# A change to a kernel

A Trainium2 kernel in raw Bass. Each change is traced through the code before it is run; then its result is given, and at the end why.

## The inputs

From the reference program:

~~~python
D_MODEL = 1024
BATCH = 1
SEQ = 512
DEPTH = 1
PLE_DIM = 256
HEAD_DIM = 64
D_CONF = 3 * D_MODEL // 8
D_SHORT = 3 * D_MODEL // 8
D_POOL = D_MODEL - D_CONF - D_SHORT
D_IN = 2 * D_CONF + 3 * D_SHORT + D_POOL
IN_SPLITS = tuple(int(v) for v in np.cumsum([D_CONF, D_CONF, D_SHORT, D_SHORT, D_SHORT]))
CONF_KERNEL = 31
SHORT_KERNEL = 3
POOL_WINDOWS = (2, 4, 8, 16)
N_POOL_GROUPS = len(POOL_WINDOWS)
POOL_GROUP = D_POOL // N_POOL_GROUPS
N_EXPERTS = 32
TOP_K = 4
D_EXPERT = D_MODEL
SWIGLU_LIMIT = 7.0
SWIGLU_ALPHA = 1.702
MOE_BLOCK = 128
LN_EPS = 1e-5
DEEPNORM_ALPHA = float((2 * DEPTH) ** 0.25)
DEEPNORM_BETA = float((8 * DEPTH) ** -0.25)
CTX_LEN = 256
GRID_W = 64
CHUNK = 64
EPS = 1e-6
A_HEADS = 8
A_DK = 128
A_DV = 128
A_CONV = 3
B_HEADS = 8
B_DK = 128
B_DV = 128
P_HEADS = 8
P_NKEYS = 128
P_EXPERTS = P_NKEYS * P_NKEYS
P_TOPK = 16
P_DQ = 128
P_BLOCK = 128
A_QKV = A_HEADS * (2 * A_DK + A_DV)
A_GATE = A_HEADS * A_DV
A_AB = 4 * A_HEADS
def setup_inputs(seed=0):
    out = dict(first_inputs(seed))
    for name, value in second_inputs(seed + 1).items():
        if name != "x":
            out[name + "_2"] = value
    return out
def setup_inputs(seed=0):
    import zlib
    import numpy as np
    out = dict(_drawn_inputs(seed))
    spreads = {}
    factors = {'conv_a_b': 3.426,
     'ln_a_b': 4.742,
     'router_b': 3.22,
     'b_gate_up': 8.0,
     'b_down': 6.585,
     'ln2_b': 2.712,
     'ctx_2': 6.857,
     'c_ctx_2': 8.0,
     'b_ada_2': 4.49,
     'norm1_w_2': 8.0,
     'a_log_2': 3.041,
     'gdn_norm_w_2': 8.0,
     'lb_logits_2': 8.0,
     'hg_norm_w_2': 8.0,
     'norm2_w_2': 8.0,
     'w_query_2': 8.0,
     'sub_keys_2': 8.0,
     'expert_u_2': 8.0,
     'expert_v_2': 8.0,
     'final_norm_w_2': 2.96}
    for name, (base, spread) in spreads.items():
        noise = np.random.default_rng([zlib.crc32(name.encode()), seed]).standard_normal(out[name].shape)
        drawn = base * np.exp(spread * noise) if base else spread * noise
        out[name] = __import__('jax').numpy.asarray(drawn.astype(out[name].dtype))
    for name, factor in factors.items():
        out[name] = (out[name] * factor).astype(out[name].dtype)
    return out
~~~

## The kernel

This version passes the check below. Parts that the changes do not touch are left out, as marked.

~~~python
from contextlib import ExitStack
import concourse.bass as bass
import numpy as np
from concourse import mybir
F32 = mybir.dt.float32
F32R = mybir.dt.float32r
U32 = mybir.dt.uint32
I32 = mybir.dt.int32
ACT = mybir.ActivationFunctionType
ALU = mybir.AluOpType
AX = mybir.AxisListType
P = 128
D = 1024
DC = D // P
SEQ = 512
TT = SEQ // P
CTX = 256
# ... lines 18 to 20 left out
class Order:
    def __init__(self, eng, sem):
        self.eng, self.sem = eng, sem
        self.base, self.i, self.per, self.n = 0, 0, 0, 0
    def now(self):
        return self.base + self.i * self.per + self.n
# ... lines 27 to 34 left out
        o.base, o.n = o.base + o.n, 0
# ... lines 36 to 49 left out
        o.base, o.i, o.per, o.n = o.base + n * o.per, 0, 0, 0
# ... lines 51 to 61 left out
class Scope:
    def __init__(self, nc, phase):
        self.nc, self.phase, self.ctx, self.sems = nc, phase, ExitStack(), []
    def __enter__(self):
        self.ctx.__enter__()
        return self
    def __exit__(self, *args):
        self.ctx.__exit__(*args)
        self.nc.clear_and_free_semaphores(self.sems)
        self.nc.all_engine_barrier()
    def sb(self, name, shape, dt=F32):
        return self.ctx.enter_context(self.nc.sbuf_tensor(f"{self.phase}_{name}", shape, dt))
    def ps(self, name, shape):
        return self.ctx.enter_context(self.nc.psum_tensor(f"{self.phase}_{name}", shape, F32))
    def sem(self, name):
        self.sems.append(self.nc.alloc_semaphore(f"{self.phase}_{name}"))
        return self.sems[-1]
    def block(self):
        return self.ctx.enter_context(self.nc.Block())
def at_first(i):
    return isinstance(i, int) and i == 0
class Projection:
    SLOTS = 4
    def __init__(self, s, name, w, first, tiles, moving, psum, split=False, follows=None, before=None):
        self.w, self.first, self.tiles = w, first, tiles
        self.chunks = w.shape[2]
        self.moving, self.psum = moving, psum
        self.follows = follows
        shared = follows or before
        self.slots = shared.slots if shared else s.sb(name + "_w", [P, self.SLOTS, self.chunks, P])
        self.split = split
        if split:
            if follows:
                self.high, self.low = follows.high, follows.low
            else:
                self.high, self.low = (s.sb(f"{name}_w_{part}", [P, self.SLOTS, self.chunks, P], F32R) for part in ("high", "low"))
            self.high_made, self.low_made = s.sem(name + "_w_high_made"), s.sem(name + "_w_low_made")
        self.loaded = [s.sem(f"{name}_w_loaded{n}") for n in range(self.SLOTS)]
        self.products = s.sem(name + "_products")
        self.taken = s.sem(name + "_taken")
        assert tiles % self.SLOTS == 0
# ... lines 103 to 108 left out
    def loads(self, eng, after=None, begun=False, then=None):
# ... lines 110 to 173 left out
class Marks:
    def __init__(self, sem, names):
        self.sem, self.names, self.done, self.waited = sem, names, 0, {}
        assert len(set(names)) == len(names)
# ... lines 178 to 186 left out
class Steps:
    def __init__(self, sem, names):
        self.sem, self.names, self.at = sem, names, 0
        assert len(set(names)) == len(names)
    def mark(self, name, ins):
        assert self.names[self.at] == name, (self.names[self.at], name)
        self.at = (self.at + 1) % len(self.names)
# ... lines 194 to 203 left out
EXPERTS = 32
CONF, SHORT, POOLD = 384, 384, 256
TAPS_A, TAPS_B = 31, 3
CT = CONF // P
WINDOWS = (2, 4, 8, 16)
Z_TILES = (2 * CONF + 3 * SHORT + POOLD) // P
ADA_COLS, ADA_FIRST, ADA_ALL = 512, 4, 12
class Modulation:
    def __init__(self, s, w, blocks, bank, turn, silu_c, mod, b_ada, two, ready):
        self.w, self.blocks, self.bank, self.turn, self.ready = w, blocks, bank, turn, ready
        self.silu_c, self.mod, self.b_ada, self.two = silu_c, mod, b_ada, two
        self.slots = [s.sb(f"ada_w{n}", [P, DC, ADA_COLS]) for n in range(2)]
        self.rows = s.sb("ada_rows", [2, len(blocks), ADA_COLS])
        self.loaded = [s.sem(f"ada_w_loaded{n}") for n in range(2)]
        self.products, self.taken, self.turned, self.added = (s.sem(f"ada_{n}") for n in ("products", "taken", "turned", "added"))
    def load(self, sp, i):
        need(sp, self.products, i - 1)
        sp.dma_start(self.slots[i % 2][:], self.w[self.blocks[i]]).then_inc(self.loaded[i % 2], 16)
    def multiply(self, pe, i):
        pe.wait_ge(self.ready, 1)
        pe.wait_ge(self.loaded[i % 2], 16 * (i // 2 + 1))
# ... lines 225 to 228 left out
    def take(self, act, i):
        act.wait_ge(self.products, i + 1)
        act.activation(self.rows[:, i], self.bank[0:2, :], ACT.Copy).then_inc(self.taken, 1)
    def turn_all(self, pe):
        pe.wait_ge(self.taken, len(self.blocks))
        for i in range(len(self.blocks)):
            for j in range(ADA_COLS // P):
                n = i * ADA_COLS // P + j
                last = pe.transpose(self.turn[:, 2 * n:2 * n + 2], self.rows[:, i, j * P:(j + 1) * P], self.two[0:2, :])
        last.then_inc(self.turned, 1)
    def add(self, v):
        n = len(self.blocks) * ADA_COLS // P
# ... lines 241 to 264 stand in the diff
        pw = s.sb("pw", [P, 2, P])
        pscale = s.sb("pscale", [P, 2])
# ... lines 267 to 273 stand in the diff
        mod = s.sb("mod", [P, ADA_FIRST * 4, 2])
        b_ada = s.sb("b_ada", [P, ADA_FIRST * 4])
# ... lines 276 to 279 left out
        res = z_first[:, 0:DC]
        tpad = upad[:, :, TAPS_A - TAPS_B:]
# ... lines 282 to 290 stand in the diff
        block = s.block()
        SMALL = 15
        IN, LN_A = len(ORDER), CT
        at = {}
        @block.vector
        def _(v):
            o = Order(v, dve)
            tapped = [0] * CT
            body = slice(16, 16 + SEQ)
# ... lines 300 to 306 left out
            def tap(c, j):
                v.wait_ge(dve, tapped[c])
                if j:
                    ins = v.scalar_tensor_tensor(conv[:, c], upad[:, c, j:j + SEQ], wa[:, c, j:j + 1], conv[:, c], ALU.mult, ALU.add)
# ... lines 311 to 388 left out
            v.wait_ge(mean_1, 1)
# ... lines 390 to 392 left out
            v.wait_ge(rooted_1, 2)
            at["scaled1"] = o.now()
            for c in range(DC):
                o.mark(v.scalar_tensor_tensor(res[:, c], res[:, c], ln1[:, 0, c:c + 1], stat[:], ALU.mult, ALU.mult))
            ada.add(v)
        @block.sync
        def _(sp):
# ... lines 400 to 403 left out
            for c in range(DC):
                sp.dma_start(xT[:, c], d["xT"][c * P:(c + 1) * P]).then_inc(x_loaded, 16)
# ... lines 406 to 409 left out
            for n in range(DC):
                need(sp, w_low_made, n - SLOTS + 1)
                sp.dma_start(w_out[:, n % SLOTS], d["w_out"][n]).then_inc(out_loaded[n % SLOTS], 16)
# ... lines 413 to 425 stand in the diff
                             (colsa[:, 0], d["conv_a_b"]), (colsa[:, 1], d["ln_a_g"]), (colsa[:, 2], d["ln_a_b"]),
                             (pscale[:], d["pool_scale"]), (ln1[:, 0], d["ln1_g"]), (ln1[:, 1], d["ln1_b"]),
# ... lines 428 to 432 left out
            pool.memset(ones_a[:], 1.0 / CONF).then_inc(zeroed, 1)
            pool.memset(ones_d[:], 1.0 / D).then_inc(zeroed, 1)
            pool.memset(eps[:], LN_EPS).then_inc(zeroed, 1)
            pool.memset(two[:], 0.0).then_inc(zeroed, 1)
            pool.iota(inv[:], [[0, 4], [1, 16]], base=1, channel_multiplier=0,
                      allow_small_or_imprecise_dtypes=True).then_inc(ramp, 1)
            pool.wait_ge(zeroed, 7)
            for g in range(4):
                lo = 64 * (g % 2)
                pool.dma_start(pw[lo:lo + 64, g // 2, lo:lo + 64], d["pool_w"][g]).then_inc(loads, 16)
# ... lines 443 to 445 left out
            pool.affine_select(out=two[:], in_=two[:], compare_op=ALU.not_equal, fill=1.0, base=0,
                               pattern=[[-1, 2]], channel_multiplier=1).then_inc(zeroed, 1)
# ... lines 448 to 508 left out
        def _(act):
# ... lines 510 to 544 left out
            for c in range(CT):
                act.wait_ge(dve, at["normed"] + c + 1)
                act.activation(y[:, c], conv[:, c], ACT.Silu, scale=colsa[:, 1, c:c + 1],
                               bias=colsa[:, 2, c:c + 1]).then_inc(gated_a, 1)
                act.wait_ge(gated_a, c + 1)
                high_y(DC - CT + c)
# ... lines 551 to 554 left out
            act.wait_ge(y_low_made, DC)
            for c in range(DC):
                act.wait_ge(dve, at["centred1"] + c + 1)
                act.activation(y[:, c], res[:, c], ACT.Square).then_inc(squared_1, 1)
            ada.take(act, 2)
            act.preload_act_table_set(LOG_EXP)
            act.wait_ge(var_1, 1)
            root(bank[3][:], rooted_1)
            ada.take(act, 3)
            for c in range(DC):
                act.wait_ge(dve, at["scaled1"] + c + 1)
                act.activation(y[:, c], res[:, c], ACT.Identity, bias=ln1[:, 1, c:c + 1]).then_inc(normed_1, 1)
CT_ROWS = CTX // P
TOP = 4
# ... lines 569 to 586 stand in the diff
        lo_base = s.sb("lo_base", [P, EXPERTS])
        blocks = s.sb("blocks", [P, SPILL])
# ... lines 589 to 608 left out
        table = s.sb("table", [P, SPILL + 1], I32)
        swap = [s.ps(f"swap{n}", [P, 512]) for n in range(2)]
# ... lines 611 to 617 stand in the diff
        exped, dve = s.sem("exponentials"), s.sem("dve_steps")
        gate_done, proj_done, gate_sig, ple_taken = (s.sem(n) for n in ("gate_done", "proj_done", "gate_sig", "ple_taken"))
        scattered, stored, stored2 = s.sem("rows_scattered"), s.sem("small_stored"), s.sem("rest_stored")
        ctx_rows, ctx_sq, ctxT = s.sb("context_rows", [P, CT_ROWS, D]), s.sb("context_sq", [P, D]), s.sb("contextT", [P, DC, CTX])
        ctx_sum, ctx_root = s.sb("context_sum", [P, CT_ROWS]), s.sb("context_root", [P, CT_ROWS])
        ctx_mod, ctx_scale, w1 = s.sb("context_mod", [P, 2 * DC, 2]), s.sb("context_scale", [P, DC]), s.sb("w1", [P, DC])
        ctx_loaded, ctx_squared, ctx_rooted, ctx_steps, ctx_turned, ctx_stored = (s.sem("context_" + n) for n in (
            "loaded", "squared", "rooted", "steps", "turned", "stored"))
        block = s.block()
        at = {}
# ... lines 628 to 634 stand in the diff
                o.mark(v.tensor_tensor(logits[:, t], lbank[:, t], rb[:], ALU.add))
            v.wait_ge(dve, o.now())
            for t in range(TT):
                o.mark(v.max(top[:, t], logits[:, t]))
            v.wait_ge(dve, o.now())
# ... lines 640 to 642 left out
            v.wait_ge(dve, o.now())
            at["top"] = o.now()
# ... lines 645 to 648 left out
            v.wait_ge(dve, o.now())
            for t in range(TT):
                o.mark(v.tensor_reduce(picked[:, t], hot[:, t].rearrange("p k e -> p e k"), AX.X, ALU.add))
            at["picked"] = o.now()
# ... lines 653 to 655 left out
            v.wait_ge(dve, o.now())
# ... lines 657 to 666 left out
            v.wait_ge(dve, o.now())
# ... lines 668 to 671 left out
            v.wait_ge(dve, o.now())
            for t in range(TT):
                o.mark(v.tensor_reduce(dest[:, t], pick[:, t], AX.X, ALU.add))
            v.wait_ge(dve, o.now())
            o.link(v.tensor_copy(desti[:], dest[:]))
            at["dest"] = o.now()
            for b in range(SPILL):
                o.mark(v.tensor_scalar(below[:, b], spill_end[:], blocks[:, b:b + 1], None, ALU.is_le))
            v.wait_ge(dve, o.now())
# ... lines 681 to 683 left out
            v.wait_ge(dve, o.now())
            o.link(v.tensor_copy(table[:], tablef[:]))
            v.wait_ge(exped, TT)
            o.link(v.reciprocal(esum[:], esum[:]))
            for t in range(TT):
# ... lines 689 to 694 stand in the diff
                v.tensor_scalar(ctx_scale[:], ctx_mod[:, DC:2 * DC, 1], 1.0, None, ALU.add).then_inc(ctx_steps, 1)
                v.wait_ge(ctx_squared, CT_ROWS)
                v.tensor_scalar(ctx_root[:], ctx_sum[:], 1.0 / D, RMS_EPS, ALU.mult, ALU.add).then_inc(ctx_steps, 1)
                v.wait_ge(ctx_steps, 2)
                v.tensor_tensor(ctx_scale[:], ctx_scale[:], w1[:], ALU.mult).then_inc(ctx_steps, 1)
            def norm_context():
                v.wait_ge(ctx_rooted, 1)
                v.reciprocal(ctx_root[:], ctx_root[:]).then_inc(ctx_steps, 1)
                v.wait_ge(ctx_steps, 4)
                for r in range(CT_ROWS):
                    v.tensor_scalar(ctx_rows[:, r], ctx_rows[:, r], ctx_root[:, r:r + 1], None, ALU.mult).then_inc(ctx_steps, 1)
            def take_context(q):
                v.wait_ge(ctx_turned, q + 1)
                for c in (2 * q, 2 * q + 1):
                    v.tensor_scalar(ctxT[:, c], swap[q % 2][:, c % 2 * CTX:(c % 2 + 1) * CTX], ctx_scale[:, c:c + 1], ctx_mod[:, c, 1:2],
                                    ALU.mult, ALU.add).then_inc(ctx_steps, 1)
            for n in range(2 * TT):
                t, half = n // 2, slice(n % 2 * 512, n % 2 * 512 + 512)
# ... lines 713 to 719 left out
                v.wait_ge(proj_done, n + 1)
                v.tensor_tensor(rest[:, t, half], psig[:, n % 2], pbank[n % 2][:], ALU.mult).then_inc(ple_taken, 1)
# ... lines 722 to 750 stand in the diff
            pool.memset(before[:], 1.0).then_inc(consts, 1)
            pool.memset(ones[:], 1.0).then_inc(built, 1)
            pool.iota(lane[:], [[1, EXPERTS]], base=0, channel_multiplier=0,
                      allow_small_or_imprecise_dtypes=True).then_inc(built, 1)
            pool.iota(lo_base[:], [[P, EXPERTS]], base=0, channel_multiplier=0,
                      allow_small_or_imprecise_dtypes=True).then_inc(built, 1)
            pool.iota(blocks[:], [[1, SPILL]], base=0, channel_multiplier=0,
                      allow_small_or_imprecise_dtypes=True).then_inc(built, 1)
            pool.wait_ge(consts, 2)
            pool.affine_select(out=ident[:], in_=ident[:], compare_op=ALU.not_equal, fill=1.0, base=0,
# ... lines 761 to 766 stand in the diff
                for k in range(TOP):
                    pool.indirect_dma_start(out=d["rows"], out_offset=bass.IndirectOffsetOnAxis(ap=desti[:, t, k:k + 1], axis=0),
                                            in_=htok[:, t, :], in_offset=None).then_inc(scattered, 16)
# ... lines 770 to 777 stand in the diff
            last.then_inc(logit_done, 1)
            pe.wait_ge(consts, 4)
            for n in range(2 * TT):
                need(pe, htok_copied, n - 1)
                for c in range(4):
                    last = pe.transpose(swap[n % 2][:, c * P:(c + 1) * P],
                                        hT[:, n % 2 * 4 + c, n // 2 * P:(n // 2 + 1) * P], ident[:])
                last.then_inc(swapped, 1)
            pe.wait_ge(dve, at["picked"])
            pe.wait_ge(built, 4)
# ... lines 788 to 794 left out
            def turn_context(q):
                pe.wait_ge(ctx_steps, 4 + CT_ROWS + max(2 * q - 2, 0))
# ... lines 797 to 801 left out
            pe.wait_ge(wp_loaded, 32)
            pe.wait_ge(wg_loaded, 16)
            for n in range(2 * TT):
                t, half = n // 2, slice(n % 2 * 512, n % 2 * 512 + 512)
# ... lines 806 to 816 left out
        def _(act):
# ... lines 818 to 821 left out
            for t in range(TT):
                act.activation(egate[:, t], top[:, t, 0:TOP], ACT.Exp, bias=negmax[:, t:t + 1],
                               accum_out=esum[:, t:t + 1]).then_inc(exped, 1)
            for n in range(2 * TT):
                if n == 1:
                    act.wait_ge(ctx_loaded, 48)
                    for r in range(CT_ROWS):
                        need(act, ctx_squared, r)
                        act.activation(ctx_sq[:], ctx_rows[:, r], ACT.Square, accum_out=ctx_sum[:, r:r + 1]).then_inc(ctx_squared, 1)
                if n == 2:
                    act.wait_ge(ctx_steps, 3)
                    act.activation(ctx_root[:], ctx_root[:], ACT.Sqrt).then_inc(ctx_rooted, 1)
                act.wait_ge(gate_done, n + 1)
                need(act, ple_taken, n - 1)
                act.activation(psig[:, n % 2], gbank[n % 2][:], ACT.Sigmoid).then_inc(gate_sig, 1)
# ... lines 837 to 867 stand in the diff
        a_swaps, a_high, a_low = s.sem("act_transposed"), s.sem("act_high_made"), s.sem("act_low_made")
# ... lines 869 to 877 stand in the diff
        later = lambda i: not isinstance(i, int) or i > 0
        def spill(eng, body):
            eng.wait_ge(table_loaded, 16)
# ... lines 881 to 891 left out
        def _(sp):
            def load_rows(i):
                need(sp, x_swaps, 2 * i)
                sp.dma_start(rows[:], d["rows"][bass.ds(i * P, P), :]).then_inc(rows_loaded, 16)
            def load_gu(i, e, j):
                need(sp, gu_low, 8 * i + (j - 3))
                sp.dma_start(raw[:, gu_slot[j]], d["w_gate_up"][e, j]).then_inc(loaded[gu_slot[j]], 16)
            def store(i):
                sp.wait_ge(y_taken, 2 * (i + 1))
# ... lines 901 to 907 stand in the diff
                if not isinstance(i, int):
                    store(i - 2)
# ... lines 910 to 919 left out
                store(i)
            spill(sp, more)
# ... lines 922 to 934 stand in the diff
            def body(i):
                if not later(i):
                    pool.wait_ge(bias_cut, 4)
# ... lines 938 to 947 left out
        def _(pe):
            def swap_rows(i):
                pe.wait_ge(rows_loaded, 16 * (i + 1))
                for q in range(2):
                    need(pe, a_low, 2 * (i - 1) + q)
                    for c in range(4):
                        last = pe.transpose(swap[q][:, c * P:(c + 1) * P], rows[:, (4 * q + c) * P:(4 * q + c + 1) * P], ident[:])
# ... lines 955 to 970 left out
            def gate_up(i, j):
                h = j // 4
                pe.wait_ge(gu_low, 8 * i + (j + 1))
                for c in range(2):
                    last = passes(gu[h], 2 * (j % 4) + c, slice(c * D, (c + 1) * D), high[:, gu_slot[j]], low[:, gu_slot[j]], xh, xl,
# ... lines 976 to 986 left out
            def down_unit(i, j):
                pe.wait_ge(dn_low, 4 * i + (j + 1))
                pe.wait_ge(a_low, 2 * i + (j // 2 + 1))
                for c in range(2):
# ... lines 991 to 997 stand in the diff
                    pe.wait_ge(bias_cut, 2)
# ... lines 999 to 1002 left out
                if later(i):
                    swap_act(i - 1, 1)
                gate_up(i, 3)
                if later(i):
                    for j in (2, 3):
                        down_unit(i - 1, j)
                else:
                    pe.wait_ge(bias_cut, 4)
# ... lines 1011 to 1042 left out
        def _(act):
            def cut_gu(i, j):
                act.wait_ge(loaded[gu_slot[j]], 16 * (2 * i + (j // 4 + 1)))
                need(act, gu_used, 8 * i + (j - 3))
                act.activation(high[:, gu_slot[j]], raw[:, gu_slot[j]], ACT.Copy).then_inc(gu_high, 1)
            def cut_down(i, j):
                act.wait_ge(loaded[dn_slot[j]], 16 * (2 * i + (j // 2 + 1)))
                need(act, dn_used, 4 * i + (j - 1))
                act.activation(high[:, dn_slot[j]], raw[:, dn_slot[j]], ACT.Copy).then_inc(dn_high, 1)
# ... lines 1052 to 1063 left out
            def take_y(i):
                act.wait_ge(dn_used, 4 * (i + 1))
# ... lines 1066 to 1078 stand in the diff
                    cut_gu(i, j)
                    if not later(i) and j == 1:
                        act.wait_ge(bias_cut, 2)
                        act.activation(other_cols(bias[:]), other_cols(staged), ACT.Copy).then_inc(bias_cut, 1)
                if later(i):
# ... lines 1084 to 1089 left out
                if later(i):
# ... lines 1091 to 1122 left out
        def _(v):
# ... lines 1124 to 1126 left out
            def row_for_down(i, e):
                need(v, dn_used, 4 * (i - 1) + 1)
                v.tensor_scalar(row_dn[:], full[:], sel[:, bass.ds(e, 1)], None, ALU.mult).then_inc(dn_row, 1)
            def low_gu(i, j):
                v.wait_ge(gu_high, 8 * i + (j + 1))
                slot = gu_slot[j]
                v.tensor_tensor(low[:, slot], raw[:, slot], high[:, slot].bitcast(F32), ALU.subtract).then_inc(gu_low, 1)
            def low_down(i, j):
                v.wait_ge(dn_high, 4 * i + (j + 1))
                slot = dn_slot[j]
                v.tensor_tensor(low[:, slot], raw[:, slot], high[:, slot].bitcast(F32), ALU.subtract).then_inc(dn_low, 1)
            def low_rows(i):
                for q in range(2):
                    v.wait_ge(x_high, 2 * i + (q + 1))
                    part = slice(4 * q, 4 * q + 4)
                    v.tensor_tensor(xl[:, part], swap[q][:].rearrange("p (c n) -> p c n", n=P), xh[:, part].bitcast(F32),
                                    ALU.subtract).then_inc(x_low, 1)
            def low_act(i, h):
                v.wait_ge(a_high, 2 * i + (h + 1))
                part = slice(4 * h, 4 * h + 4)
# ... lines 1147 to 1152 left out
            def finish(i, h):
                v.wait_ge(up_made, 2 * i + (h + 1))
# ... lines 1155 to 1170 stand in the diff
                    low_gu(i, j)
                    if not later(i) and j == 1:
                        low_bias(other_cols, 3)
                if later(i):
# ... lines 1175 to 1220 left out
TOK = SEQ + CTX
# ... lines 1222 to 1226 left out
def input_phase(nc, d):
    EARLY = 8
    tok, ctx = slice(0, SEQ), slice(SEQ, TOK)
    with Scope(nc, "zin") as s:
        hic, loc = (s.sb(f"context_{part}", [P, DC, CTX], F32R) for part in ("high", "low"))
        hT = s.sb("hT", [P, DC, TOK])
        xT = s.sb("xT", [P, DC, SEQ])
        sq = s.sb("sq", [P, 2, SEQ])
# ... lines 1235 to 1242 left out
        ident, ones = s.sb("ident", [P, P]), s.sb("ones", [P, P])
# ... lines 1244 to 1247 left out
        mod, scale = s.sb("mod", [P, 2 * DC, 2]), s.sb("scale", [P, DC, 2])
# ... lines 1249 to 1251 left out
        late, b_ada = s.sb("late_mod", [P, 4 * DC]), s.sb("b_ada", [P, 4 * DC])
# ... lines 1253 to 1259 left out
        both = Projection(s, "both", d["w_in_2"], EARLY, BOTH - EARLY, lambda c: [(hi[:, c], lo[:, c]), (hic[:, c], loc[:, c])],
                          [[b[0][:], b[1][:]] for b in bank], split=True, follows=parts)
        only = Projection(s, "only", d["w_in_2"], BOTH, ONLY, lambda c: [(hi[:, c], lo[:, c])], [[b[0][:]] for b in bank],
                          split=True, follows=both)
# ... lines 1264 to 1266 left out
        hi, lo = (s.sb(f"hT_{part}", [P, DC, SEQ], F32R) for part in ("high", "low"))
# ... lines 1268 to 1274 left out
        made, dve, rooted, scale_made = (s.sem(n) for n in ("made", "dve_steps", "rooted", "scale_made"))
# ... lines 1276 to 1290 left out
        at = {}
        @block.sync
        def _(sp):
            rest = d["rest"].rearrange("(t p) c -> p t c", p=P)
# ... lines 1295 to 1354 left out
        def _(pool):
# ... lines 1356 to 1359 left out
            pool.affine_select(out=ident[:], in_=ident[:], compare_op=ALU.not_equal, fill=1.0, base=0,
                               pattern=[[-1, P]], channel_multiplier=1).then_inc(made, 1)
# ... lines 1362 to 1548 left out
NB = TOK // P
NBX = SEQ // P
PADDED = SEQ + CTX + 4
WIDE = PADDED - 2
# ... lines 1553 to 1562 left out
def delta_phase(nc, d):
# ... lines 1564 to 1568 left out
    with Scope(nc, "gdn") as s:
        zq, zk, zv, zg = (s.sb(n, [P, w]) for n, w in (("zq", SEQ + 2), ("zk", PADDED), ("zv", PADDED), ("zg", SEQ)))
        cq, ck, cv = (s.sb(n, [P, w]) for n, w in (("cq", SEQ), ("ck", WIDE), ("cv", WIDE)))
        sq, sk, sv = (s.sb(n, [P, w]) for n, w in (("sq", SEQ), ("sk", WIDE), ("sv", WIDE)))
# ... lines 1573 to 1582 left out
        vn, rest = s.sb("vn", [P, NB, 2, P]), s.sb("rest", [P, 2, P])
# ... lines 1584 to 1590 left out
        ident, ones = s.sb("ident", [P, P]), s.sb("ones", [P, P])
        seen = [s.sb(f"seen{r}", [P, P]) for r in dirs]
# ... lines 1593 to 1599 left out
        rows = grow[0]
# ... lines 1601 to 1607 left out
        loaded = {n: s.sem(f"{n}_loaded") for n in ("q", "k", "v", "g", "grow")}
        small, made, stored, pre_v, pre_a, pre_t, grow_stored = (s.sem(n) for n in (
            "small_loaded", "made", "stored", "setup_dve", "setup_act", "setup_pe", "grow_stored"))
# ... lines 1611 to 1640 left out
        half = lambda r: slice(r * NB, (r + 1) * NB)
# ... lines 1642 to 1706 left out
        def _(pool):
# ... lines 1708 to 1714 left out
            pool.affine_select(out=ident[:], in_=ident[:], compare_op=ALU.not_equal, fill=1.0, base=0,
                               pattern=[[-1, P]], channel_multiplier=1).then_inc(made, 1)
            for r, sign in enumerate((1, -1)):
                pool.affine_select(out=seen[r][:], in_=seen[r][:], compare_op=ALU.is_ge, fill=0.0, base=0,
                                   pattern=[[sign, P]], channel_multiplier=-sign).then_inc(made, 1)
                pool.affine_select(out=hide[r][:], in_=hide[r][:], compare_op=ALU.is_gt, fill=BIG, base=0,
                                   pattern=[[-sign, P]], channel_multiplier=sign).then_inc(made, 1)
                pool.affine_select(out=hidet[r][:], in_=hidet[r][:], compare_op=ALU.is_ge, fill=-BIG, base=0,
                                   pattern=[[sign, P]], channel_multiplier=-sign).then_inc(made, 1)
# ... lines 1724 to 2063 left out
        def _(ve):
# ... lines 2065 to 2089 left out
            def conv(h, n, j):
# ... lines 2091 to 2292 left out
CHUNK = 64
# ... lines 2294 to 2297 left out
def scan_phase(nc, d):
# ... lines 2299 to 2305 left out
    with Scope(nc, "gla") as s:
# ... lines 2307 to 2318 left out
        sq, inv = (s.sb(n, [P, SEQ]) for n in ("sq", "inv"))
# ... lines 2320 to 2323 left out
        ident, ones = s.sb("ident", [P, P]), s.sb("ones", [P, P])
# ... lines 2325 to 2341 left out
        loaded = {n: s.sem(f"{n}_loaded") for n in ("f0", "f1", "i", "q", "g")}
        small, made, stored, lbs = s.sem("small_loaded"), s.sem("made"), s.sem("stored"), s.sem("bounds")
# ... lines 2344 to 2551 left out
        def _(pe):
# ... lines 2553 to 2583 left out
            def updates(h, r):
# ... lines 2585 to 2591 left out
                for n in range(2):
                    if n:
                        TS.after(pe, f"kv0_{x}", h)
                    for c in sorted(chunks[r][:-1])[(n + r) % 2::2]:
                        half = slice(c % 2 * CHUNK, c % 2 * CHUNK + CHUNK)
# ... lines 2597 to 2764 left out
def merge_phase(nc, d, th, tl, tok, ring, begun):
    TILES, SLOTS = 3 * DC, 4
    with Scope(nc, "merge") as s:
        mh, ml = (s.sb(n, [P, DC, SEQ], F32R) for n in ("oa_high", "oa_low"))
        mg, x2, x3 = s.sb("mg", [P, 2 * DC, SEQ]), s.sb("x2", [P, DC, SEQ]), s.sb("x3", [P, DC, SEQ])
        raw, high, low_part = ring
        part = s.sb("part", [P, 2, SEQ])
        sq = s.sb("sq", [P, 2, SEQ])
        root = s.sb("root", [P, SEQ])
        last_t = s.sb("last_t", [P, DC, P])
        mod, w2, scale = s.sb("mod", [P, 4 * DC]), s.sb("w2", [P, DC]), s.sb("scale", [P, DC])
        ones, ident, eps = s.sb("ones", [P, P]), s.sb("ident", [P, P]), s.sb("eps", [P, 1])
# ... lines 2777 to 2878 left out
        def _(pool):
# ... lines 2880 to 2883 left out
            pool.affine_select(out=ident[:], in_=ident[:], compare_op=ALU.not_equal, fill=1.0, base=0,
                               pattern=[[-1, P]], channel_multiplier=1).then_inc(made, 1)
# ... lines 2886 to 2974 left out
def peer_phase(nc, d, th, tl, tok, ring, begun):
# ... lines 2976 to 2986 left out
    with Scope(nc, "peer") as s:
        raw, high, low_part = ring
# ... lines 2989 to 3003 left out
        ident, ones = s.sb("ident", [P, P]), s.sb("ones", [P, P])
# ... lines 3005 to 3009 left out
        mod, wf = s.sb("mod", [P, 4 * DC]), s.sb("wf", [P, DC])
# ... lines 3011 to 3013 left out
        rows = s.sb("rows", [P, SLOTS, 2 * D])
# ... lines 3015 to 3020 left out
        rest = whole[:, 6:8].rearrange("p a t -> p (a t)").rearrange("p (t c k) -> p t c k", t=TT, c=2)
# ... lines 3022 to 3028 left out
        sq = [early[:, SEQ * (n + 1):SEQ * (n + 2)] for n in range(2)]
# ... lines 3030 to 3047 left out
        V = Marks(s.sem("dve_steps"), ["t0"] + n2("m") + ["t1"] + n2("i") + n2("r") + ["t2"] + n2("n") + ["t3"] + n2("j") + n1("cand") + ["t4"] + n1("bm")
                  + ["t5"] + n1("bi") + n1("br") + ["t6"] + n1("bn") + ["t7"] + n1("bj")
                  + ["negmax", "pos0", "pos1", "posf", "topf"] + [f"{n}{c}" for c in range(2) for n in ("is", "at", "e")]
                  + ["pair", "inv", "cell", "expert", "gates"])
# ... lines 3052 to 3055 left out
        at = {}
# ... lines 3057 to 3063 left out
        def _(v):
# ... lines 3065 to 3093 left out
            for h in range(HEADS):
                T.after(v, "scores", h)
                lo, hi = slice(0, 8), slice(8, 16)
# ... lines 3097 to 3190 left out
            def gating(m):
                pair, half = divmod(m, 2)
# ... lines 3193 to 3276 left out
        def _(pool):
# ... lines 3278 to 3284 left out
            pool.affine_select(out=ident[:], in_=ident[:], compare_op=ALU.not_equal, fill=1.0, base=0,
                               pattern=[[-1, P]], channel_multiplier=1).then_inc(made, 1)
# ... lines 3287 to 3361 left out
        def _(act):
# ... lines 3363 to 3416 left out
            for c in range(DC):
                act.wait_ge(dve, c + 1)
                need(act, summed, c - 1)
                act.activation(sq[c % 2], x3[:, c], ACT.Square).then_inc(squared, 1)
            act.wait_ge(summed, DC)
            act.activation(root, bank[0][:], ACT.Ln, scale=1.0 / D, bias=eps[:]).then_inc(rooted, 1)
            act.wait_ge(rooted, 1)
            act.activation(root, root, ACT.Exp, scale=-0.5).then_inc(rooted, 1)
def last_phases(nc, d):
    with Scope(nc, "kept") as s:
        th, tl = (s.sb(n, [P, DC, SEQ], F32R) for n in ("t_high", "t_low"))
        tok = s.sb("tok", [P, D])
        ring = s.sb("raw", [P, 4, D])
        parts = [s.sb(n, [P, 4, D], F32R) for n in ("high", "low")]
# ... lines 3431 to 3439 stand in the diff
    "zT": ((BOTH + ONLY + MERGED, P, TOK), F32), "ab": ((P, TOK // P, AB), F32), "grow": ((2 * HEADS, TOK), F32),
    "oaT": ((HEADS, P, SEQ), F32), "obT": ((HEADS, P, SEQ), F32), "x3T": ((P, DC, SEQ), F32),
    "hidden": ((PEER_KEYS // 2, P, 2, DENSE), F32), "gate_matrix": ((PEER_KEYS, PEER_KEYS, DENSE), F32),
}
def program(nc, d):
    for name, (shape, dt) in SCRATCH.items():
        d[name] = nc.dram_tensor(name, shape, dt, kind="Internal").ap()
    for phase in PHASES:
# ... lines 3448 to 3457 left out
def layout(i):
    r = {"xT": i["x"][0].T, "pT": i["p"][0, 0].T, "ctx_2": i["ctx_2"][0]}
# ... lines 3460 to 3501 left out
~~~

## The check

Each version is built for the chip and then run in the instruction-level simulator with its race detector on. The run must end, and the outputs must be finite and agree with the reference within bounds. A version can fail by a data race, a semaphore race, a deadlock, NaN or inf, wrong values, a read of memory that it has not written, or a refusal by the build. The simulator fills memory that was never written with NaN and refuses most reads of bytes that still belong to an earlier tile.

## Change 1, to the kernel above

~~~diff
--- before.py
+++ after.py
@@ -241,24 +241,27 @@
         v.wait_ge(self.turned, 1)
         v.tensor_tensor(self.mod[:], self.turn[:, 0:2 * n].rearrange("p (n q) -> p n q", q=2),
                         self.b_ada[:].unsqueeze(2).to_broadcast([P, n, 2]), ALU.add).then_inc(self.added, 1)
-def mixer_phase(nc, d):
+def halves_of(raw, n):
+    return raw[:, n:n + 2].rearrange("p a n -> p (a n)")
+def stages_of(raw, n):
+    return halves_of(raw, n).rearrange("p (c t) -> p c t", t=SEQ)
+def mixer_phase(nc, d, kept):
     ORDER = (0, 3, 1, 4, 2, 5, 15, 16, 9, 12, 10, 13, 11, 14, 6, 7, 8)
     SLOTS = 4
     Y_ORDER = (3, 4, 5, 6, 7, 0, 1, 2)
     with Scope(nc, "mix") as s:
-        xT = s.sb("xT", [P, DC, SEQ])
+        xT, y = stages_of(kept.raw, 0), stages_of(kept.raw, 2)
+        conv, sq = (stages_of(kept.raw, 4)[:, n * CT:(n + 1) * CT] for n in range(2))
+        stat = halves_of(kept.raw, 4)[:, 2 * CT * SEQ:(2 * CT + 1) * SEQ]
+        ones_a, ones_d = (halves_of(kept.raw, 4)[:, (2 * CT + 1) * SEQ + n * P:(2 * CT + 1) * SEQ + (n + 1) * P] for n in range(2))
         z_first = s.sb("z", [P, Z_TILES - DC, SEQ])
         with ExitStack() as front:
             z_last = front.enter_context(nc.sbuf_tensor("mix_z_last", [P, DC, SEQ], F32))
             w_in = front.enter_context(nc.sbuf_tensor("mix_w_in", [P, SLOTS, DC, P], F32))
         y_high, w_high = s.sb("y_high", [P, DC, SEQ], F32R), s.sb("w_high", [P, SLOTS, DC, P], F32R)
         y_low = s.sb("y_low", [P, DC, SEQ], F32R)
-        y = s.sb("y", [P, DC, SEQ])
         sig = s.sb("sig", [P, CT, SEQ])
         upad = s.sb("upad", [P, CT, SEQ + TAPS_A - 1])
-        conv = s.sb("conv", [P, CT, SEQ])
-        sq = s.sb("sq", [P, CT, SEQ])
-        stat = s.sb("stat", [P, SEQ])
         wa = s.sb("wa", [P, CT, TAPS_A])
         colsa = s.sb("colsa", [P, 3, CT])
         wb = s.sb("wb", [P, CT, TAPS_B])
@@ -267,7 +270,6 @@
         ln1 = s.sb("ln1", [P, 2, DC])
         psums = s.sb("psums", [P, 2, 2, SEQ + 16])
         inv = s.sb("inv", [P, 4, 16])
-        ones_a, ones_d = s.sb("ones_a", [P, P]), s.sb("ones_d", [P, P])
         two, eps = s.sb("two", [P, 2]), s.sb("eps", [P, 1])
         cs = s.sb("cs", [P, 2, DC])
         silu_c = s.sb("silu_c", [P, DC, 2])
@@ -282,9 +284,9 @@
         bank = [s.ps(f"bank{n}", [P, SEQ]) for n in range(8)]
         names = ("small_loaded", "padding_zeroed", "ramp_ready", "x_loaded", "products", "taken", "pool_products", "mean_a", "var_a",
                  "squared_a", "rooted_a", "gated_a", "silu_made", "out_products", "mean_1", "squared_1", "var_1", "rooted_1", "normed_1",
-                 "dve_steps", "rows_cleared", "mod_stored", "h_stored", "w_out_high", "w_out_low", "y_high_made", "y_low_made")
+                 "dve_steps", "rows_cleared", "mod_stored", "w_out_high", "w_out_low", "y_high_made", "y_low_made")
         (loads, zeroed, ramp, x_loaded, products, taken, pool_products, mean_a, var_a, squared_a, rooted_a, gated_a, silu_made,
-         out_products, mean_1, squared_1, var_1, rooted_1, normed_1, dve, cleared, mod_stored, h_stored, w_high_made, w_low_made, y_high_made, y_low_made) = (s.sem(n) for n in names)
+         out_products, mean_1, squared_1, var_1, rooted_1, normed_1, dve, cleared, mod_stored, w_high_made, w_low_made, y_high_made, y_low_made) = (s.sem(n) for n in names)
         in_loaded = [s.sem(f"w_in_loaded{n}") for n in range(SLOTS)]
         out_loaded = [s.sem(f"w_out_loaded{n}") for n in range(SLOTS)]
         ada = Modulation(s, d["w_ada_2"], range(ADA_FIRST), bank[6], bank[7], silu_c, mod, b_ada, two, silu_made)
@@ -413,13 +415,11 @@
                 if n == SLOTS - 1:
                     ada.load(sp, 2)
                     ada.load(sp, 3)
-            for c in range(DC):
-                sp.wait_ge(normed_1, c + 1)
-                sp.dma_start(d["hT"][c * P:(c + 1) * P], y[:, c]).then_inc(h_stored, 16)
+            sp.dma_start(kept.rw[:], d["router_w"]).then_inc(kept.router_loaded, 16)
+            sp.dma_start(kept.rb[:], d["router_b"].to_broadcast([P, EXPERTS])).then_inc(kept.router_loaded, 16)
             sp.wait_ge(ada.added, 1)
             sp.dma_start(d["mod"][:, 0:ADA_FIRST * 4], mod[:]).then_inc(mod_stored, 16)
             sp.wait_ge(mod_stored, 16)
-            sp.wait_ge(h_stored, 16 * DC)
         @block.gpsimd
         def _(pool):
             for dst, src in ((wa[:], d["conv_a_w"]), (wb[:], d["conv_b_w"]),
@@ -569,18 +569,17 @@
 SPILL = SEQ * TOP // P
 BLOCKS = EXPERTS + SPILL
 PLE = 256
-def route_phase(nc, d):
+def route_phase(nc, d, kept):
     with Scope(nc, "route") as s:
-        hT = s.sb("hT", [P, DC, SEQ])
+        hT = stages_of(kept.raw, 2)
+        staged = halves_of(kept.raw, 4)[:, 0:3 * D]
+        rw, rb, ident, full, sel = kept.rw, kept.rb, kept.ident, kept.full, kept.sel
         htok = s.sb("htok", [P, TT, D])
-        rw = s.sb("rw", [P, DC, EXPERTS])
-        rb = s.sb("rb", [P, EXPERTS])
         wg = s.sb("wg", [P, DC, D])
         wp = s.sb("wp", [P, PLE // P, D])
         pT = s.sb("pT", [P, PLE // P, SEQ])
         rest = s.sb("rest", [P, TT, D])
         psig = s.sb("psig", [P, 2, 512])
-        ident = s.sb("ident", [P, P])
         before = s.sb("before", [P, P])
         ones = s.sb("ones", [P, P])
         lane = s.sb("lane", [P, EXPERTS])
@@ -611,7 +610,7 @@
         lbank, rbank = s.ps("logit_bank", [P, TT, EXPERTS]), s.ps("rank_bank", [P, TT + 1, EXPERTS])
         gbank = [s.ps(f"gate_bank{n}", [P, 512]) for n in range(2)]
         pbank = [s.ps(f"proj_bank{n}", [P, 512]) for n in range(2)]
-        h_loaded, r_loaded, wp_loaded, wg_loaded = (s.sem(n) for n in ("h_loaded", "r_loaded", "wp_loaded", "wg_loaded"))
+        wp_loaded, wg_loaded = (s.sem(n) for n in ("wp_loaded", "wg_loaded"))
         consts, built = s.sem("consts"), s.sem("consts_built")
         logit_done, ranked = s.sem("logits_done"), s.sem("ranks_done")
         swapped, htok_copied = s.sem("transposed"), s.sem("rows_copied")
@@ -628,7 +627,7 @@
         @block.vector
         def _(v):
             o = Order(v, dve)
-            v.wait_ge(r_loaded, 32)
+            v.wait_ge(kept.router_loaded, 32)
             v.wait_ge(built, 4)
             v.wait_ge(logit_done, 1)
             for t in range(TT):
@@ -689,6 +688,8 @@
                 o.mark(v.tensor_scalar(gates[:, t], egate[:, t], esum[:, t:t + 1], None, ALU.mult))
             v.wait_ge(dve, o.now())
             at["gates"] = o.now()
+            v.wait_ge(consts, 4)
+            v.tensor_tensor(sel[:], ident[:, 0:EXPERTS], ident[:, EXPERTS:2 * EXPERTS], ALU.add).then_inc(kept.consts, 1)
             v.wait_ge(htok_copied, 2 * TT)
             def scale_context():
                 v.wait_ge(ctx_loaded, 48)
@@ -722,29 +723,36 @@
                 v.wait_ge(ple_taken, n + 1)
                 o.mark(v.scalar_tensor_tensor(rest[:, t, half], htok[:, t, half], ALPHA, rest[:, t, half],
                                               ALU.mult, ALU.add))
-            at["rest"] = o.now()
+                at["rest", n] = o.now()
         @block.sync
         def _(sp):
-            sp.dma_start(hT[:], d["hT"].rearrange("(c p) t -> p c t", p=P)).then_inc(h_loaded, 16)
-            sp.dma_start(rw[:], d["router_w"]).then_inc(r_loaded, 16)
-            sp.dma_start(rb[:], d["router_b"].to_broadcast([P, EXPERTS])).then_inc(r_loaded, 16)
             sp.dma_start(wp[:], d["ple_w_proj"]).then_inc(wp_loaded, 16)
             sp.dma_start(pT[:], d["pT"].rearrange("(c p) t -> p c t", p=P)).then_inc(wp_loaded, 16)
             sp.dma_start(wg[:], d["ple_w_gate"]).then_inc(wg_loaded, 16)
             sp.dma_start(ctx_rows[:], d["ctx_2"].rearrange("(r p) c -> p r c", p=P)).then_inc(ctx_loaded, 16)
             sp.dma_start(ctx_mod[:], d["mod"][:, 0:2 * DC]).then_inc(ctx_loaded, 16)
             sp.dma_start(w1[:], d["norm1_w_2"]).then_inc(ctx_loaded, 16)
+            for lo in (0, EXPERTS):
+                sp.dma_start(staged[lo:lo + EXPERTS, 0:2 * D], d["b_gate_up"]).then_inc(kept.bias_loaded, 16)
+                sp.dma_start(staged[lo:lo + EXPERTS, 2 * D:], d["b_down"]).then_inc(kept.bias_loaded, 16)
+            for j in range(2):
+                sp.dma_start(kept.raw[:, j], d["w_gate_up"][0, j]).then_inc(kept.loaded[j], 16)
             sp.wait_ge(dve, at["gates"])
             sp.dma_start(d["dest"], desti[:]).then_inc(stored, 16)
             sp.dma_start(d["gates"], gates[:]).then_inc(stored, 16)
             sp.dma_start(d["spill_table"], table[0:1, :]).then_inc(stored, 16)
-            sp.wait_ge(dve, at["rest"])
-            sp.dma_start(d["rest"].rearrange("(t p) c -> p t c", p=P), rest[:]).then_inc(stored2, 16)
-            sp.wait_ge(ctx_steps, 4 + CT_ROWS + DC)
-            sp.dma_start(d["context"], ctxT[:]).then_inc(ctx_stored, 16)
+            rest_rows = d["rest"].rearrange("(t p) c -> p t c", p=P)
+            for n in range(2 * TT):
+                sp.wait_ge(dve, at["rest", n])
+                half = slice(n % 2 * 512, n % 2 * 512 + 512)
+                sp.dma_start(rest_rows[:, n // 2, half], rest[:, n // 2, half]).then_inc(stored2, 16)
+                if n > 3:
+                    two = slice(2 * (n - 4), 2 * (n - 4) + 2)
+                    sp.wait_ge(ctx_steps, 4 + CT_ROWS + 2 * (n - 3))
+                    sp.dma_start(d["context"][:, two], ctxT[:, two]).then_inc(ctx_stored, 16)
             sp.wait_ge(stored, 48)
-            sp.wait_ge(stored2, 16)
-            sp.wait_ge(ctx_stored, 16)
+            sp.wait_ge(stored2, 16 * 2 * TT)
+            sp.wait_ge(ctx_stored, 16 * DC // 2)
         @block.gpsimd
         def _(pool):
             pool.memset(ident[:], 0.0).then_inc(consts, 1)
@@ -761,6 +769,9 @@
                                pattern=[[-1, P]], channel_multiplier=1).then_inc(consts, 1)
             pool.affine_select(out=before[:], in_=before[:], compare_op=ALU.is_gt, fill=0.0, base=0,
                                pattern=[[1, P]], channel_multiplier=-1).then_inc(consts, 1)
+            pool.memset(full[:], 1.0).then_inc(built, 1)
+            pool.wait_ge(built, 5)
+            pool.memset(staged[2 * EXPERTS:], 0.0).then_inc(kept.consts, 1)
             pool.wait_ge(dve, at["dest"])
             pool.wait_ge(htok_copied, 2 * TT)
             for t in range(TT):
@@ -770,8 +781,7 @@
             pool.wait_ge(scattered, 16 * TT * TOP)
         @block.tensor
         def _(pe):
-            pe.wait_ge(h_loaded, 16)
-            pe.wait_ge(r_loaded, 32)
+            pe.wait_ge(kept.router_loaded, 32)
             for t in range(TT):
                 for c in range(DC):
                     last = pe.matmul(lbank[:, t], hT[:, c, t * P:(t + 1) * P], rw[:, c], start=c == 0, stop=c == DC - 1)
@@ -837,31 +847,27 @@
 LIMIT = 7.0
 SWISH = 1.702
 HALVES = 2
-def expert_phase(nc, d):
+def expert_phase(nc, d, kept):
     UNIT = 2 * D
     TOGETHER = 4
     with Scope(nc, "moe") as s:
         rows = s.sb("rows", [P, D])
         xh, xl = (s.sb(n, [P, DC, P], F32R) for n in ("x_high", "x_low"))
         ah, al = (s.sb(n, [P, DC, P], F32R) for n in ("act_high", "act_low"))
-        raw = s.sb("raw", [P, 6, UNIT])
+        raw, ident, full, sel, loaded, bias_loaded = kept.raw, kept.ident, kept.full, kept.sel, kept.loaded, kept.bias_loaded
         high, low = (s.sb(n, [P, 6, UNIT], F32R) for n in ("high", "low"))
         bias = s.sb("bias", [P, 3 * D], F32R)
-        sel = s.sb("sel", [P, EXPERTS])
-        full = s.sb("full", [P, P])
         row_gu, row_dn = s.sb("bias_row_gate_up", [P, P], F32R), s.sb("bias_row_down", [P, P], F32R)
         gate = s.sb("gate", [P, HALVES, 512])
         up = s.sb("up", [P, HALVES, 512])
         swish = s.sb("swish", [P, HALVES, 512])
         act_rows = s.sb("act_rows", [P, HALVES, 512])
         y = s.sb("y", [P, D])
-        ident = s.sb("ident", [P, P])
         table = s.sb("table", [1, SPILL + 1], I32)
         gu = [[s.ps(f"gate_bank{h}", [P, 512]), s.ps(f"up_bank{h}", [P, 512])] for h in range(HALVES)]
         down = [s.ps(f"down_bank{q}", [P, 512]) for q in range(2)]
         swap = [s.ps(f"swap_bank{q}", [P, 512]) for q in range(2)]
-        loaded = [s.sem(f"unit_loaded{n}") for n in range(6)]
-        rows_loaded, bias_loaded, table_loaded = s.sem("rows_loaded"), s.sem("bias_loaded"), s.sem("table_loaded")
+        rows_loaded, table_loaded = s.sem("rows_loaded"), s.sem("table_loaded")
         gu_high, gu_low, gu_used = s.sem("gate_up_high"), s.sem("gate_up_low"), s.sem("gate_up_used")
         dn_high, dn_low, dn_used = s.sem("down_high"), s.sem("down_low"), s.sem("down_used")
         x_swaps, x_high, x_low = s.sem("rows_transposed"), s.sem("x_high_made"), s.sem("x_low_made")
@@ -869,9 +875,9 @@
         gate_made, up_made, swish_made, act_made = (s.sem(n) for n in ("gate_made", "up_made", "swish_made", "act_made"))
         y_taken, y_stored = s.sem("y_taken"), s.sem("y_stored")
         gu_row, dn_row = s.sem("bias_row_gate_up_set"), s.sem("bias_row_down_set")
-        made, bias_cut, rest_cleared = s.sem("consts_made"), s.sem("bias_cut"), s.sem("bias_rest_cleared")
+        bias_cut = s.sem("bias_cut")
         block = s.block()
-        staged = raw[:, 4:6].rearrange("p a n -> p (a n)")[:, 0:3 * D]
+        staged = halves_of(raw, 4)[:, 0:3 * D]
         gu_slot, dn_slot = (0, 1, 2, 3, 0, 1, 2, 3), (4, 5, 4, 5)
         first_cols = lambda a: a.rearrange("p (q n) -> p q n", q=3)[:, :, 0:512]
         other_cols = lambda a: a.rearrange("p (q n) -> p q n", q=3)[:, :, 512:]
@@ -901,7 +907,7 @@
                 sp.dma_start(d["expert_rows"][bass.ds(i * P, P), :], y[:]).then_inc(y_stored, 16)
             def body(i):
                 load_rows(i)
-                for j in range(4):
+                for j in range(4) if later(i) else (2, 3):
                     load_gu(i, i, j)
                 if not later(i):
                     sp.dma_start(table[:], d["spill_table"]).then_inc(table_loaded, 16)
@@ -922,13 +928,6 @@
             sp.wait_ge(y_stored, 16 * EXPERTS)
         @block.gpsimd
         def _(pool):
-            pool.memset(ident[:], 0.0).then_inc(made, 1)
-            pool.wait_ge(made, 1)
-            pool.affine_select(out=ident[:], in_=ident[:], compare_op=ALU.not_equal, fill=1.0, base=0,
-                               pattern=[[-1, P]], channel_multiplier=1).then_inc(made, 1)
-            pool.memset(full[:], 1.0).then_inc(made, 1)
-            pool.wait_ge(made, 3)
-            pool.memset(staged[2 * EXPERTS:], 0.0).then_inc(rest_cleared, 1)
             def load_down(i, e, j):
                 need(pool, dn_low, 4 * i + (j - 1))
                 pool.dma_start(raw[:, dn_slot[j]], d["w_down"][e, j]).then_inc(loaded[dn_slot[j]], 16)
@@ -991,7 +990,7 @@
                     last = passes(down, 2 * j + c, slice(c * D, (c + 1) * D), high[:, dn_slot[j]], low[:, dn_slot[j]], ah, al,
                                   stop=j == 3 and c == 1)
                 last.then_inc(dn_used, 1)
-            pe.wait_ge(made, 2)
+            pe.wait_ge(kept.consts, 2)
             swap_rows(0)
             def body(i, last=False):
                 if not later(i):
@@ -1066,13 +1065,10 @@
                 need(act, y_stored, 16 * i)
                 for q in range(2):
                     act.activation(y[:, q * 512:(q + 1) * 512], down[q][:], ACT.Copy).then_inc(y_taken, 1)
-            for lo in (0, EXPERTS):
-                act.dma_start(staged[lo:lo + EXPERTS, 0:2 * D], d["b_gate_up"]).then_inc(bias_loaded, 16)
-                act.dma_start(staged[lo:lo + EXPERTS, 2 * D:], d["b_down"]).then_inc(bias_loaded, 16)
+            act.wait_ge(kept.consts, 2)
+            act.wait_ge(bias_loaded, 64)
+            act.activation(first_cols(bias[:]), first_cols(staged), ACT.Copy).then_inc(bias_cut, 1)
             take_rows(0)
-            act.wait_ge(bias_loaded, 64)
-            act.wait_ge(rest_cleared, 1)
-            act.activation(first_cols(bias[:]), first_cols(staged), ACT.Copy).then_inc(bias_cut, 1)
             cut_gu(0, 0)
             def body(i, last=False):
                 for j in range(1, 4):
@@ -1155,16 +1151,14 @@
                 v.wait_ge(swish_made, 2 * i + (h + 1))
                 need(v, a_swaps, 2 * (i - 1) + (h + 1))
                 v.scalar_tensor_tensor(act_rows[:, h], up[:, h], 1.0, swish[:, h], ALU.add, ALU.mult).then_inc(act_made, 1)
-            v.wait_ge(made, 3)
+            v.wait_ge(kept.consts, 2)
             second = slice(EXPERTS, 2 * EXPERTS)
             def low_bias(cols, n):
                 v.wait_ge(bias_cut, n)
                 v.tensor_tensor(cols(bias[second]), cols(staged[second]), cols(bias[second]).bitcast(F32), ALU.subtract).then_inc(bias_cut, 1)
-            v.tensor_tensor(sel[:], ident[:, 0:EXPERTS], ident[:, EXPERTS:2 * EXPERTS], ALU.add).then_inc(made, 1)
-            v.wait_ge(made, 4)
             row_for_gu(0, 0)
+            low_bias(first_cols, 1)
             low_rows(0)
-            low_bias(first_cols, 1)
             low_gu(0, 0)
             def body(i, last=False):
                 for j in range(1, 4):
@@ -3431,9 +3425,22 @@
         begun = [s.sem(f"unit_loaded{n}") for n in range(4)]
         merge_phase(nc, d, th, tl, tok, (ring, *parts), begun)
         peer_phase(nc, d, th, tl, tok, (ring, *parts), begun)
-PHASES = (mixer_phase, route_phase, expert_phase, input_phase, delta_phase, scan_phase, last_phases)
+class Kept:
+    def __init__(self, s):
+        self.raw = s.sb("raw", [P, 6, 2 * D])
+        self.rw, self.rb = s.sb("router_w", [P, DC, EXPERTS]), s.sb("router_b", [P, EXPERTS])
+        self.ident, self.full, self.sel = s.sb("ident", [P, P]), s.sb("full", [P, P]), s.sb("sel", [P, EXPERTS])
+        self.router_loaded, self.bias_loaded, self.consts = (s.sem(n) for n in ("router_loaded", "bias_loaded", "consts"))
+        self.loaded = [s.sem(f"unit_loaded{n}") for n in range(6)]
+def first_phases(nc, d):
+    with Scope(nc, "front") as s:
+        kept = Kept(s)
+        mixer_phase(nc, d, kept)
+        route_phase(nc, d, kept)
+        expert_phase(nc, d, kept)
+PHASES = (first_phases, input_phase, delta_phase, scan_phase, last_phases)
 SCRATCH = {
-    "hT": ((D, SEQ), F32), "mod": ((P, 2 * DC, 2), F32), "late_mod": ((P, 4 * DC), F32), "rows": ((BLOCKS * P, D), F32),
+    "mod": ((P, 2 * DC, 2), F32), "late_mod": ((P, 4 * DC), F32), "rows": ((BLOCKS * P, D), F32),
     "dest": ((P, TT, TOP), U32), "gates": ((P, TT, TOP), F32), "spill_table": ((1, SPILL + 1), I32), "rest": ((SEQ, D), F32),
     "expert_rows": ((BLOCKS * P, D), F32), "x2T": ((P, DC, SEQ), F32),
     "context": ((P, DC, CTX), F32), "normed": ((P, DC, SEQ), F32),
~~~

### Trace

1. Hunks in order.
- H1: `xT`, `y`, `conv`, `sq`, `stat`, `ones_a`, `ones_d` become views of `kept.raw` (slots 0-1, 2-3, 4-5).
- H2: the `ones_a`/`ones_d` allocation goes.
- H3: semaphore `h_stored` goes.
- H4: the `hT` stores and their `normed_1` waits go; mixer SP loads `kept.rw`, `kept.rb` on `router_loaded`.
- H5: route `hT` is raw slots 2-3, `staged` is slots 4-5; `rw`, `rb`, `ident`, `full`, `sel` come from `kept`.
- H6, H7: `h_loaded`, `r_loaded` go; DVE waits `router_loaded` 32.
- H8: DVE builds `sel`, incrementing `kept.consts`.
- H9: per-n marks `at["rest", n]`; bias loads, `w_gate_up` prefetch into slots 0, 1; `rest` and `context` stores in pieces.
- H10: Pool memsets `full` and `staged[64:]`.
- H11: PE drops `h_loaded`.
- H12, H13: expert phase takes `raw`, `loaded`, `bias_loaded` and constants from `kept`.
- H14: of the first four units, the first trip loads only j = 2, 3.
- H15 to H18: expert constants go; waits move to `kept.consts`; ACT and DVE prologues reordered.
- H19: `Kept`, `first_phases`; scratch `hT` goes.

2. View arithmetic. `halves_of` gives 4096 fp32 per partition, `stages_of` 8 × 512, matching `[P, DC, SEQ]`. In slots 4-5: `conv` 0..1535, `sq` 1536..3071, `stat` 3072..3583, `ones_a` 3584..3711, `ones_d` 3712..3839. All are disjoint and below 4096.

3. Space. Mixer gives up 16 + 16 + 6 + 6 + 2 + 1 = 47 KiB and gains `raw` at 48 KiB plus about 2.3 KiB (`rw` 1024, `rb` 128, `ident` 512, `full` 512, `sel` 128 bytes): growth near 3 KiB. Route gives up `hT` 16 KiB and gains 32 KiB net. Printed route tiles: `raw` 48, `htok` 16, `wg` 32, `wp` 8, `pT` 4, `rest` 16, `psig` 4, context 8 + 4 + 8, about 150 KiB of roughly 208; the omitted tiles are small tables. Expert grows by 1152 bytes: `raw`, `high`, `low` 144, `bias` 12, four halves tiles 16, `xh`..`al` 16, `rows` and `y` 8, small about 4, near 200 KiB. It fits; the mixer total cannot be formed.

4. Does route read `hT` before the mixer writes it? The last writer is ACT: `act.activation(y[:, c], res[:, c], ACT.Identity, ...).then_inc(normed_1, 1)`, all c, so slots 2-3 are fully written. Previously SP ran `sp.wait_ge(normed_1, c + 1)` up to 8. That wait is removed. Ordering now rests on `self.nc.all_engine_barrier()` in `Scope.__exit__`. The same exit calls `clear_and_free_semaphores(self.sems)` before the barrier. Suspicion: the clear of `normed_1` is unordered with the eight increments, as no printed line waits on it any more. `self.ctx.__exit__` closes the block first; lines 448 to 508 and others are left out, and the Trainium skill does not say what the block exit synchronises. The printed lines do not show a failure, and the point stays a risk.

5. `router_loaded`. Two SP DMAs bring it to 32; it belongs to scope "front", so the mixer exit does not clear it. No mixer engine waits for it, but PE and DVE in route both run `wait_ge(kept.router_loaded, 32)`, the full count. Nothing else writes `rw` or `rb`. Closed by those two waits.

6. `staged` in route. The DMAs write partitions 0..31 and 32..63, columns 0..2047 and 2048..3071; the memset covers partitions 64..127. The three writers are disjoint. Earlier users of those bytes (`conv`, `sq`) finished in the mixer, before the barrier. Pool runs `pool.wait_ge(built, 5)` between its two memsets, which touch different tensors anyway.

7. `built` gains a fifth increment. Waiters `v.wait_ge(built, 4)` and `pe.wait_ge(built, 4)`: could `full` stand in for an iota? All five come from Pool. The Trainium skill, GPSIMD Engine Reference, says an instruction completes when all eight cores are done, and warns that cores run ahead of each other. Each core takes its share of each instruction in turn, so `full` cannot complete on all cores before the earlier `blocks` iota has. Count 4 still means `ones`, `lane`, `lo_base`, `blocks`.

8. `sel`. `v.wait_ge(consts, 4)`: two memsets plus two `affine_select` give 4, so `ident` is final. Both inputs start at partition 0. PE also only reads `ident`. `kept.consts` reaches 2 from `sel` (DVE) and the `staged` memset (Pool); every waiter uses 2, the full count, so no mixed value is accepted. `full` is covered because the memset that increments `kept.consts` follows `wait_ge(built, 5)`. The increment is not on `dve`, so `Order` counts are untouched.

9. Piecewise stores. `at["rest", n]` is set inside the loop after the mark, and the vector block is traced before the sync block. n = 0 stores t 0, columns 0..511; n = 7 stores t 3, columns 512..1023; eight stores give 128 = `16 * 2 * TT`. Context: `ctx_steps` is 3 after scale, 4 after the reciprocal, 6 after two rows, then +2 per `take_context(q)`. n = 4 waits 8 and stores chunks 0-1; n = 5 waits 10; n = 7 waits 14, the old total 4 + 2 + 8, and stores 6-7. All increments come from DVE, whose queue the Trainium skill, PSUM page, calls strict FIFO. Four stores give 64 = `16 * DC // 2`. Deadlock? DVE waits on PE and ACT, not on these stores, so the stores add no cycle; where lines 713 to 719 place the calls is left out.

10. Prefetch. Slots 0, 1 were `xT`, dead after the mixer; route's `hT` is slots 2-3, untouched. `loaded[0]`, `loaded[1]` reach 16. `cut_gu(0, j)` waits `16 * (0 + j // 4 + 1)` = 16 for j = 0, 1: met by the prefetch. j = 2, 3 load in trip 0 with `need` values -1 and 0, overwriting `hT` after the route barrier. j = 4 on slot 0 waits `gu_low` 1 and brings 32, matching `cut_gu(0, 4)`. Trip 1, j = 0 gives 48 = 16 × 3. `later(0)` is False, `later` of a register is True; the conditional parses as the iterable. Counts are unchanged.

11. Expert prologue. Removed waits: `made` 2 and 3 and 4, `rest_cleared` 1, replaced by `kept.consts` 2. ACT waits `bias_loaded` 64 (four DMAs), cuts, then `take_rows(0)`. DVE runs `row_for_gu`, then `low_bias(first_cols, 1)` needing `bias_cut` 1, which ACT gives without depending on DVE; `low_rows(0)` needs `x_high` from `take_rows`, which follows. No cycle. Pool's `wait_ge(bias_cut, 4)` still guards slots 4-5 against `load_down`. The Pool block keeps its body.

12. Weighing. No printed line yields a certain fault. The open risk is step 4, the unwaited `normed_1` at the mixer exit; mixer space is second. The riskiest new access is PE's read of `hT` in raw slots 2-3, closed by `self.nc.all_engine_barrier()`. The forecast is a pass.

Verdict before the run: it passes the check (chance of passing: 72 in 100).

### Result

The version passed the check. It also gave the right result on a Trainium2 chip.

## Why change 1 passed

A near version failed with a data race:

~~~text
RaceCondition: Serialization hazard (Pool instruction with Q7 core 4 writing SBUF partitions 64-79 then Pool instruction with Q7 core 0 writing SBUF partitions 64-79): the earlier instruction is Pool instruction #59 and engine Pool is only synchronized with Pool instructions through #52 when the current instruction issues; two Q7 cores both reading, or both writing, the same 16 SBUF partitions at the same time can corrupt data and hang the Pool engine (seen on trn2 hardware). Make the Pool engine wait for the earlier instruction's completion before it issues the current one.
Earlier instruction:
[cut]
~~~

From that version to this one:

~~~diff
--- before.py
+++ after.py
@@ -770,5 +770,6 @@
             pool.affine_select(out=before[:], in_=before[:], compare_op=ALU.is_gt, fill=0.0, base=0,
                                pattern=[[1, P]], channel_multiplier=-1).then_inc(consts, 1)
-            pool.memset(full[:], 1.0).then_inc(kept.consts, 1)
+            pool.memset(full[:], 1.0).then_inc(built, 1)
+            pool.wait_ge(built, 5)
             pool.memset(staged[2 * EXPERTS:], 0.0).then_inc(kept.consts, 1)
             pool.wait_ge(dve, at["dest"])
@@ -990,5 +991,5 @@
                                   stop=j == 3 and c == 1)
                 last.then_inc(dn_used, 1)
-            pe.wait_ge(kept.consts, 3)
+            pe.wait_ge(kept.consts, 2)
             swap_rows(0)
             def body(i, last=False):
@@ -1065,5 +1066,5 @@
                 for q in range(2):
                     act.activation(y[:, q * 512:(q + 1) * 512], down[q][:], ACT.Copy).then_inc(y_taken, 1)
-            act.wait_ge(kept.consts, 3)
+            act.wait_ge(kept.consts, 2)
             act.wait_ge(bias_loaded, 64)
             act.activation(first_cols(bias[:]), first_cols(staged), ACT.Copy).then_inc(bias_cut, 1)
@@ -1151,5 +1152,5 @@
                 need(v, a_swaps, 2 * (i - 1) + (h + 1))
                 v.scalar_tensor_tensor(act_rows[:, h], up[:, h], 1.0, swish[:, h], ALU.add, ALU.mult).then_inc(act_made, 1)
-            v.wait_ge(kept.consts, 3)
+            v.wait_ge(kept.consts, 2)
             second = slice(EXPERTS, 2 * EXPERTS)
             def low_bias(cols, n):
~~~

The most fragile place is the pair of Pool memsets moved into the route phase. `pool.memset(full[:], 1.0)` starts at partition 0, so Q7 core 4 writes partitions 64-79. `pool.memset(staged[2 * EXPERTS:], 0.0)` starts at partition 64. Cores are counted from the operand's start partition, so core 0 writes 64-79.

The rule comes from the message: two Q7 cores writing the same 16 partitions at once can corrupt data and hang Pool, so Pool must wait for the earlier instruction's completion. It goes by partitions, not by tensor. The Trainium skill, GPSIMD Engine Reference, agrees that consecutive Pool instructions are no barrier between cores.

The near version issues the two memsets back to back. Its message names core 4, then core 0, on 64-79, with Pool synchronized only through #52. The earlier instruction's text is cut; the count identifies it. `pool.wait_ge(consts, 2)` synchronizes Pool through the `before` memset. Taking that as #52, `ones`, three iotas and two `affine_select` are #53 to #58, so #59 is the `full` memset. The `staged` memset is the write that puts core 0 on partition 64.

Here `full` increments `built`, and `pool.wait_ge(built, 5)` stands between the two. The five increments are `ones`, `lane`, `lo_base`, `blocks` and `full`, so 5 means `full` has landed. The earlier kernel had the same pair in the expert phase, guarded by `pool.wait_ge(made, 3)`. The near version on a chip: not run.

The trace in hindsight. The forecast was right, but it missed the risk the near version exposes. Steps 8 to 11 closed the counts correctly.

Step 6 is false in dismissing the wait: the memsets "touch different tensors anyway". The hazard goes by partitions 64-79, written by core 4, then core 0, and the wait closes it. Step 11 is false in "replaced by `kept.consts` 2" for Pool's `wait_ge(made, 3)`, whose replacement is `wait_ge(built, 5)`. Step 12 ranks PE's read of `hT` as the riskiest new access and leaves out the memset pair, where the near version failed.

Steps 3 (mixer total), 4 (block exit), 9 (call placement) and 11 (`take_rows`) rested on left-out lines. The pass settles mixer space and, for the checker, the clear of `normed_1`.

To carry over. When a Pool write is moved or added, compare its start partition with that of the preceding Pool writes. If the starts differ and the partition ranges overlap, a completion wait or an explicit drain must stand between them even when the tensors differ.
